# A change to a kernel

A Trainium2 kernel in raw Bass. Each change is traced through the code before it is run; then its result is given, and at the end why.

## The inputs

From the reference program:

~~~python
D_MODEL = 1024
BATCH = 1
SEQ = 1024
DEPTH = 1
D_MIX = D_MODEL
D_A = D_MIX // 2
D_B = D_MIX - D_A
CHUNK = 128
H_A = 4
HD_A = D_A // H_A
H_B = 4
HD_B = D_B // H_B
CONV_W = 31
D_FF = 4 * D_MODEL
IN_COLS = 2 * D_A + 2 * D_B
EPS = 1e-6
DEPTH_2 = 2
N_A_LAYERS = DEPTH_2 // 2
N_B_LAYERS = DEPTH_2 - N_A_LAYERS
QB = 128
DA_HEAD_DIM = 64
DA_HEADS = D_MODEL // (2 * DA_HEAD_DIM)
DA_QK = DA_HEADS * 2 * DA_HEAD_DIM
DA_V = DA_HEADS * 2 * DA_HEAD_DIM
DA_IN = 2 * DA_QK + DA_V + DA_V
LAMBDA_INIT = tuple(0.8 - 0.6 * math.exp(-0.3 * l) for l in range(N_A_LAYERS))
SB_HEAD_DIM = 64
SB_HEADS = D_MODEL // SB_HEAD_DIM
SB_W = SB_HEADS * SB_HEAD_DIM
SB_IN = SB_W + SB_W
ROPE_THETA = 500000.0
ROT_DIM = DA_HEAD_DIM // 4
RMS_EPS = 1e-6
_drawn_inputs = setup_inputs
def setup_inputs(seed=0):
    out = dict(first_inputs(seed))
    for name, value in second_inputs(seed + 1).items():
        if name != "x":
            out[name + "_2"] = value
    return out
def setup_inputs(seed=0):
    import zlib
    import numpy as np
    out = dict(_drawn_inputs(seed))
    spreads = {}
    factors = {'sgu_ln_g': 3.856,
     'sgu_ln_b': 8.0,
     'conv_ln_b': 4.939,
     'a_norm_2': 4.021,
     'a_q_norm_2': 8.0,
     'a_k_norm_2': 8.0,
     'a_lq1_2': 7.542,
     'a_lk1_2': 5.4,
     'a_lk2_2': 4.772,
     'a_subln_2': 6.245,
     'kv_norm_2': 7.005,
     'b_norm_2': 7.102}
    for name, (base, spread) in spreads.items():
        noise = np.random.default_rng([zlib.crc32(name.encode()), seed]).standard_normal(out[name].shape)
        drawn = base * np.exp(spread * noise) if base else spread * noise
        out[name] = __import__('jax').numpy.asarray(drawn.astype(out[name].dtype))
    for name, factor in factors.items():
        out[name] = (out[name] * factor).astype(out[name].dtype)
    return out
~~~

## The kernel

This version passes the check below. Parts that the changes do not touch are left out, as marked.

~~~python
import math
from contextlib import ExitStack
import concourse.bass as bass
from concourse import mybir
F32 = mybir.dt.float32
F16 = mybir.dt.float16
BF16 = mybir.dt.bfloat16
I32 = mybir.dt.int32
ALU = mybir.AluOpType
ACT = mybir.ActivationFunctionType
AX = mybir.AxisListType
P = 128
S = 1024
# ... lines 14 to 42 left out
class Program:
    def __init__(self, engine=None):
        self.engine, self.passed = engine, {}
    def wait_ge(self, sem, value):
        if sem and self.passed.get(sem.name, 0) < value:
            self.passed[sem.name] = value
            if self.engine:
                self.engine.wait_ge(sem, value)
    def matmul(self, *a, **k):
        return self.engine.matmul(*a, **k) if self.engine else Nothing()
    def transpose(self, *a):
        return self.engine.transpose(*a) if self.engine else Nothing()
    def dma_start(self, *a):
        return self.engine.dma_start(*a) if self.engine else Nothing()
    def activation(self, *a, **k):
        return self.engine.activation(*a, **k) if self.engine else Nothing()
    def copy(self, *a):
        return self.engine.copy(*a) if self.engine else Nothing()
    def memset(self, *a):
        return self.engine.memset(*a) if self.engine else Nothing()
    def tensor_copy(self, *a):
        return self.engine.tensor_copy(*a) if self.engine else Nothing()
    def tensor_tensor(self, *a):
        return self.engine.tensor_tensor(*a) if self.engine else Nothing()
    def tensor_scalar(self, *a):
        return self.engine.tensor_scalar(*a) if self.engine else Nothing()
    def scalar_tensor_tensor(self, out, in0, scalar, in1, op0, op1):
        if not self.engine:
            return Nothing()
        return self.engine.scalar_tensor_tensor(out=out, in0=in0, scalar=scalar, in1=in1, op0=op0, op1=op1)
    def tensor_tensor_reduce(self, *a):
        return self.engine.tensor_tensor_reduce(*a) if self.engine else Nothing()
    def tensor_tensor_scan(self, *a):
        return self.engine.tensor_tensor_scan(*a) if self.engine else Nothing()
    def tensor_reduce(self, *a, **k):
        return self.engine.tensor_reduce(*a, **k) if self.engine else Nothing()
    def reciprocal(self, *a):
        return self.engine.reciprocal(*a) if self.engine else Nothing()
    def bn_stats(self, *a):
        return self.engine.bn_stats(*a) if self.engine else Nothing()
    def bn_aggr(self, *a):
        return self.engine.bn_aggr(*a) if self.engine else Nothing()
    def partition_all_reduce(self, *a):
        return self.engine.partition_all_reduce(*a) if self.engine else Nothing()
class Banks:
    def __init__(self, ps):
        self.aps = [ps[:, 512 * i:512 * i + 512] for i in range(8)]
        self.turn, self.place, self.held, self.before, self.emptied = 0, {}, {}, {}, {}
        self.among = range(8)
    def again(self):
        self.turn, self.held = 0, {}
    def take(self, key):
        i = self.among[self.turn % len(self.among)]
        self.turn += 1
        return self.take_at(key, i)
    def take_at(self, key, i):
        self.place[key], self.before[key] = i, self.held.get(i)
        self.held[i] = key
        return self.aps[i]
    def ap(self, key):
        return self.aps[self.place.get(key, 0)]
    def empty(self, keys, signal, *mark):
        up = signal.up(*mark)
        for key in keys:
            self.emptied[key] = signal.last()
        return up
    def free(self, key):
        return self.emptied.get(self.before[key], (None, 0))
TILES = [("w_in", 1024, 0), ("w_in", 1536, 0), ("w_in", 512, 0), ("w_in", 0, 0), ("w_out", 0, 0),
         ("w_out", 512, 0), ("w_ff1", 0, 0), ("w_ff1", 512, 0)]
for _c in range(2, 8):
    TILES += [("w_ff2", None, 512 * (_c - 2)), ("w_ff1", 512 * _c, 0)]
TILES += [("w_ff2", None, 3072), ("w_ff2", None, 3584)]
TILES += [("a_w_in_2", 512 * _c, 0) for _c in range(8)] + [("a_w_out_2", 0, 0), ("a_w_out_2", 512, 0)]
TILES += [("w_kv_2", 512 * _c, 0) for _c in range(4)] + [("b_w_in_2", 512 * _c, 0) for _c in range(4)]
TILES += [("b_w_out_2", 0, 0), ("b_w_out_2", 512, 0)]
UP = [6, 7, 9, 11, 13, 15, 17, 19]
DOWN = [8, 10, 12, 14, 16, 18, 20, 21]
MEASURE, CONVERT = {}, {}
# ... lines 122 to 133 stand in the diff
    if _m:
        MEASURE[_m] = _j
LOW = {(_i, _at + 1): _j for (_i, _at), _j in CONVERT.items() if (_i, _at) != (35, 8) and (_i, _at) != (30, 8)}
LOW[36, 1], LOW[31, 1] = 37, 32
BOUNDED = (24, 25, 26, 27, 30)
def block_kernel(nc, A):
    ctx = ExitStack()
    with ctx:
        def sb(name, shape, dt=F32):
            return ctx.enter_context(nc.sbuf_tensor(name, shape, dt))
        signals = {}
        def sig(name):
            if name not in signals:
                signals[name] = Signal(ctx.enter_context(nc.semaphore("s_" + name)))
            return signals[name]
        R0 = sb("R0", [P, 8192])
        R1 = sb("R1", [P, 8192])
        R2 = sb("R2", [P, 8192])
        R3 = sb("R3", [P, 4096 + 4 * (S + PAD)])
        RG = sb("RG", [P, 16384])
        WS = RG[:, 8192:16384]
        ident = sb("ident", [P, P])
        ones = sb("ones", [P, P])
        OV = sb("OV", [P, 2304])
        lng, lnb = OV[:, 0:512], OV[:, 512:1024]
        sguK = OV[:, 1024:1536].rearrange("p (h t) -> p h t", h=4)
        bias = R3[0:3, 1792:2304]
        bias_part = OV[0:3, 1792:2048].bitcast(BF16)
        bias_parts = OV[0:3, 1536:1792].bitcast(BF16)
        cent = OV[:, 2048:2176]
        taps = OV[:, 2176:2300]
        sqb = OV[:, 1024:1536]
        rp = OV[:, 1536:1792].rearrange("p (a n) -> p a n", a=2)
        rope = OV[:, 1792:2048].rearrange("p (t f) -> p t f", t=NT)
        identb = sb("identb", [P, P], BF16)
        maskb = sb("maskb", [P, P], BF16)
        cols = sb("cols", [P, 60])
        PB = sb("PB", [P, 256])
        qg, kg, subln = PB[:, 0:64], PB[:, 64:128], PB[:, 128:256]
        lamt = sb("lamt", [P, 8])
        st = sb("st", [P, 64])
        rs = sb("rs", [P, 64])
        dg = sb("dg", [P, 4, P])
        mx = sb("mx", [P, 32])
        ls = OV[:, 1792:1920]
        oss2 = sb("oss2", [P, 64])
        scl = sb("scl", [P, 128])
        oss = sb("oss", [P, 16])
        orr = sb("orr", [P, 16])
        epst = sb("epst", [P, 1])
        PS = ctx.enter_context(nc.psum_tensor("PS", [P, 4096], F32))
        banks = Banks(PS)
        xs = nc.dram_tensor("xspill", [P, 8192], F32, kind="Internal").ap()
        xs2 = nc.dram_tensor("xspill2", [P, 8192], F32, kind="Internal").ap()
        HINV = scl[:, 0:6]
        ssc = scl[:, 14:15]
        ksc, zsc, nsc, vsc = (scl[:, 6 + 2 * i:8 + 2 * i] for i in range(4))
        def col(i, n=1):
            return scl[:, i:i + n]
        def w_col(i, j):
            return col(72 + 3 * (i % 4) + j)
        def w_inv(i):
            return col(48 + i % 3)
        def w_scale(i, j=0):
            return col(51 + 2 * (i % 3) + j)
        def tile_slot(i):
            return i % 3 if i < 40 else i - 40
        def w_slot(i):
            s = tile_slot(i)
            return RG[:, 4096 * s + 4096:4096 * s + 8192].bitcast(F16)
        def w_wide(i):
            return TILES[i][1] is None
        def w_half(i, s):
            return w_slot(i)[:, 4096 * s:4096 * s + 4096].rearrange("p (k n) -> p k n", k=4 if w_wide(i) else 8)
        def w_raw(i):
            return RG[:, 12288:16384] if i == 1 else RG[:, 0:4096]
        def w_source(i):
            name, c, rows = TILES[i]
            w = A[name][0] if len(A[name].shape) == 3 else A[name]
            w = w[rows:rows + 512, :] if c is None else w[:, c:c + 512]
# ... lines 214 to 340 left out
        def tensor(e):
# ... lines 342 to 374 left out
            def feed(i, use):
                if CONVERT.get((i, use)) in BOUNDED:
                    bound(CONVERT[i, use])
# ... lines 378 to 506 left out
                    b = banks.take(key)
                    e.wait_ge(*sig("weight").at(i))
                    e.wait_ge(*banks.free(key))
                else:
                    b = banks.ap(key)
                for k in ks:
                    if part:
                        e.wait_ge(*sig("mix_low").at(n, k))
                    else:
                        e.wait_ge(*sig("gated_low").at(n, k - k % 2))
                    for ws, hs in ((0, 0), (0, 1), (1, 0)):
                        mm = e.matmul(b, w_half(i, ws)[:, 4 * part + k, 128 * mi:128 * mi + 128],
                                      MH[part][:, hs, k, cols512(n)],
                                      start=(k == 0 and ws + hs == 0), stop=(k == 3 and ws == 1))
                if 3 in ks:
                    mm.then_inc(*full.up(*key))
                    last_product[i] = key
            centre(0)
            centre(1)
            centre_sums(0)
            convolve(range(4))
            for z, (n, c, mi) in enumerate(out_order):
                if z == 1:
                    centre_sums(1)
                if z == 3:
                    centre_spread(0)
                if z == 4:
                    centre_spread(1)
                if z == 6:
                    centre(2)
                if z == 8:
                    centre_sums(2)
                if z == 11:
                    centre_spread(2)
                out_part(0, n, c, mi)
                if z < 6:
                    convolve(range(4 + 2 * z, 6 + 2 * z))
            for z, (n, c, mi) in enumerate(out_order[:4]):
                if z == 2:
                    centre(3)
                out_part(1, n, c, mi, range(3))
            centre_sums(3)
            centre_spread(3)
            banks.among = range(8)
            for z, (n, c, mi) in enumerate(out_order):
                if z == 10:
                    sums("norm2", 0)
                if z == 11:
                    spread("norm2", 0)
                out_part(1, n, c, mi, range(3, 4) if z < 4 else range(4))
            def up(c):
                for z, (mi, n) in enumerate(half_first):
                    if c == 0 and z == 1:
                        sums("norm2", 1)
                    if c == 0 and z == 2:
                        spread("norm2", 1)
                    product_t(UP[c], mi, n, h_rhs, ("up", c, mi, n), ready=h_ready("norm2", n))
            def down(key):
                _, c, mi, n = key
                e.wait_ge(*sig("f_low").at(c, n))
                product_t(DOWN[c], mi, n, lambda k, n, s: FH[c % 2][:, s, k, cols512(n)], key)
            up(0)
            up(1)
            for c in range(2, 8):
                for key in ff_middle[c]:
                    down(key)
                up(c)
            for key in ff_end[0] + ff_end[1]:
                down(key)
            for j, key in enumerate(ff_end[2]):
                if j == 6:
                    sums("final", 0)
                if j == 8:
                    spread("a_norm_2", 0)
                down(key)
            def qk_turn(u):
                b = banks.take(("qt", u))
                e.wait_ge(*sig("rotated").at(u))
                e.wait_ge(*banks.free(("qt", u)))
                for h in range(4):
# ... lines 587 to 597 stand in the diff
                if u > 2:
# ... lines 599 to 604 stand in the diff
            for t in range(NT):
                if t == 2:
                    bound(30)
                for c in range(2):
                    product_n(28 + c, t, ("gg", t, c))
            def finish_turn(i, g, bank=None):
                b = banks.take(("ot", i, g)) if bank is None else banks.take_at(("ot", i, g), bank)
                e.wait_ge(*sig("o_gated_pool").at(i) if i < 4 or i == 7 else sig("o_gated_dve").at(i))
                e.wait_ge(*banks.free(("ot", i, g)))
                for k in range(4):
                    at = 512 * g + 128 * k
                    mm = e.transpose(b[:, 128 * k:128 * k + 128], GG[:, i, at:at + 128], ident[:, :])
                mm.then_inc(*full.up("ot", i, g))
            e.wait_ge(*sig("constants").at("identity"))
            e.wait_ge(*sig("bank_dve").at("qt", 31))
            def scores(u):
                i, hs = da_groups[u]
                w = width(i)
                for c in range(2):
                    for q in range(0, da_width(u), 512):
                        banks.take_at(("za", u, c, q), da_bank(u, c) + q // 512)
                        e.wait_ge(*banks.free(("za", u, c, q)))
                for x, h in enumerate(hs):
                    z = [da_scores(u, c)[:, w * x:w * x + w] for c in range(2)]
                    for q in range(0, w, 512):
                        n = min(512, w - q)
                        for a, b in ((0, 0), (0, 1), (1, 0)):
                            for c in range(2):
                                pr = slice(64 * c, 64 * c + 64)
                                e.matmul(z[c][:, q:q + n], QT[pr, i, a, h, :], KTt[pr, b, h, q:q + n],
                                         start=(a + b == 0), stop=(a == 1))
                    mm = [e.matmul(z[c][:, w - 128:w], identb[:, :], maskb[:, :], start=False, stop=True,
                                   skip_group_check=True) for c in range(2)]
                for c in range(2):
                    mm[c].then_inc(*full.up("za", u, c))
            def turn_a(v, part):
                if 0 <= v < N and part < len(halves(da_width(v))):
                    s, at, n = halves(da_width(v))[part]
                    b = banks.take_at(("ta", v, s), 6)
                    e.wait_ge(*sig("joined_a").at(v))
                    e.wait_ge(*banks.free(("ta", v, s)))
                    for x in range(0, n, 128):
                        mm = e.transpose(b[:, x:x + 128], EA[v % 4][:, at + x:at + x + 128], ident[:, :])
                    mm.then_inc(*full.up("ta", v, s))
            N = len(da_groups)
            for u in range(N + 3):
                if u < N:
                    scores(u)
                turn_a(u - 2, 0)
                if u >= 3:
                    v = u - 3
                    i, hs = da_groups[v]
                    for x, h in enumerate(hs):
                        if h % 4 == 0:
                            banks.take_at(("pva", i, h // 4), 7)
                            e.wait_ge(*banks.free(("pva", i, h // 4)))
                            e.wait_ge(*sig("bank_act").at("vv", 1, NT - 1))
                        bo = banks.ap(("pva", i, h // 4))
                        for j in range(i + 1):
                            at = width(i) * x + 128 * j
                            e.wait_ge(*sig("turned_a").at(v, at // 512))
                            mm = e.matmul(bo[:, 128 * (h % 4):128 * (h % 4) + 128], AT[v % 2][:, at:at + 128],
                                          VV[:, j, 128 * h:128 * h + 128], start=(j == 0), stop=(j == i))
                    mm.then_inc(*full.up("pva", i, hs[-1]))
                turn_a(u - 2, 1)
                for x in {N: range(4), N + 1: range(4, 8)}.get(u, ()):
                    finish_turn(x // 2, x % 2, x % 6)
            for z, (c, n, mi) in enumerate(ao_order):
                if z in (2, 3):
                    for i in (2 * z, 2 * z + 1):
                        finish_turn(i, 0)
                        finish_turn(i, 1)
                if z == 13:
                    sums("kv_norm_2", 0)
                if z == 14:
                    spread("kv_norm_2", 0)
                e.wait_ge(*sig("bank_dve").at("ot", 4 * n + 3, 1))
                product_t(30 + c, mi, n, h_rhs, ("ao", c, mi, n))
            for c in range(2):
# ... lines 684 to 793 left out
        def vector(e):
# ... lines 795 to 830 left out
            def feed(i, use):
                if (i, use) in LOW:
                    convert_low(LOW[i, use])
                if (i, use) in MEASURE:
                    measure(MEASURE[i, use])
                if (i, use) in CONVERT:
                    factor(CONVERT[i, use])
# ... lines 838 to 1171 left out
            def up(c):
                for z in range(8):
# ... lines 1174 to 1178 left out
                    feed(UP[c], z + 1)
# ... lines 1180 to 1193 left out
            def down(key, use):
                _, c, mi, n = key
                feed(DOWN[c], use)
                if use == 1:
                    scale(DOWN[c], col(59 + c % 2))
                residual(XT, mi, n, key, DOWN[c])
            def final_factors(n):
                c = 4 * n
                e.wait_ge(*sig("final_root").at(n))
                e.reciprocal(rs[:, c:c + 4], st[:, c:c + 4]).then_inc(*step.up())
                e.wait_ge(*step.last())
                e.tensor_tensor(st[:, 16 + c:20 + c], rs[:, c:c + 4], rs[:, c:c + 4], ALU.mult).then_inc(*step.up())
                e.wait_ge(*step.last())
                e.tensor_tensor(st[:, 16 + c:20 + c], st[:, 16 + c:20 + c], banks.ap(("sums", "final", n))[:, 4:8],
                                ALU.mult).then_inc(*banks.empty([("sums", "final", n)], sig("bank_dve"), "final", n))
                e.wait_ge(*sig("final_root2").at(n))
                e.reciprocal(rs[:, 8 + c:12 + c], st[:, 8 + c:12 + c]).then_inc(*step.up())
                e.wait_ge(*step.last())
                e.tensor_tensor(rs[:, 8 + c:12 + c], rs[:, 8 + c:12 + c], rs[:, c:c + 4], ALU.mult).then_inc(*step.up())
            def final_h(n, ks):
                normalize("a_norm_2", n, XT, lambda k: SQF[n][:, k, :], ks)
            def final_x(n, ks):
                e.wait_ge(*full.at("spread", "final_g", n))
                b = banks.ap(("spread", "final_g", n))
                for k in ks:
                    x = XT[:, k, cols512(n)]
                    up_ = banks.empty([("spread", "final_g", n)], sig("final_x"), n, k) if k == 7 else sig("final_x").up(n, k)
                    e.scalar_tensor_tensor(tokens4(x), tokens4(x), gain("final_g", k), tokens4(b), ALU.mult,
                                           ALU.mult).then_inc(*up_)
            up(0)
            split_f(0)
            up(1)
            e.wait_ge(*full.at("spread", "norm2", 1))
            e.tensor_tensor(cols[:, 24:32], cols[:, 24:32], cols[:, 16:24], ALU.mult).then_inc(*sig("final_gains").up())
            for c in range(2, 8):
                for j, key in enumerate(ff_middle[c]):
                    if j == 1:
                        split_f(c - 1)
                    down(key, j + 1)
                up(c)
            for j, key in enumerate(ff_end[0]):
                if j == 1:
                    split_f(7)
                down(key, j + 1)
            for j, key in enumerate(ff_end[1]):
                down(key, j + 1)
            for j, key in enumerate(ff_end[2]):
                if j == 6:
                    final_factors(0)
                    diagonal(("norm2", 1), ("a_norm_2", 0), 8)
                if 8 <= j < 12:
                    final_h(0, range(2 * j - 16, 2 * j - 14))
                down(key, j % 8 + 9)
            g3 = lambda a: a.rearrange("p (g d) -> p g d", g=8)
            def qk_norm(u):
                which, c, t = qk_units[u]
                i, q = 22 + 2 * which + c, qkb(u)
                key = ("qk", u)
                gn = (qg, kg)[which].rearrange("p (o d) -> p o d", o=1).broadcast_to([P, 8, 64])
                if t == 0:
                    h_scale(i, "a_norm_2")
                e.wait_ge(*sig("w_scale").at(i, 0))
                e.wait_ge(*sig("qk_square").at(u))
                e.tensor_reduce(oss[:, 0:8], g3(sqb), AX.X, ALU.add).then_inc(*sig("qk_sum").up(u))
                if u >= 4:
                    e.wait_ge(*full.at("qt", u - 4))
                if u >= 16:
                    e.wait_ge(*sig("spilled").at())
                e.scalar_tensor_tensor(g3(q), g3(banks.ap(key)), w_scale(i), gn, ALU.mult, ALU.mult).then_inc(
                    *banks.empty([key], sig("qk_gain"), u))
                e.wait_ge(*sig("qk_gain").at(u))
                e.wait_ge(*sig("qk_root").at(u))
                e.reciprocal(orr[:, 8:16], orr[:, 0:8]).then_inc(*step.up())
                e.wait_ge(*step.last())
                e.tensor_tensor(g3(q), g3(q), orr[:, 8:16].rearrange("p (g o) -> p g o", o=1).broadcast_to([P, 8, 64]),
                                ALU.mult).then_inc(*sig("qk_scaled").up(u))
            def qk_low(u):
                key = ("qt", u)
                e.wait_ge(*sig("qk_high").at(u))
# ... lines 1273 to 1285 stand in the diff
                    diagonal(("final_g", 0), ("final_g", 1), 4)
                if u in (10, 11):
                    final_x(1, range(4 * u - 40, 4 * u - 36))
                qk_norm(u)
                if u > 2:
                    qk_low(u - 3)
                which, c, t = qk_units[u]
                feed(22 + 2 * which + c, t + 1)
            for c in range(2):
                for t in range(NT):
                    feed(26 + c, t + 1)
                    if c == 0 and t < 3:
                        qk_low(29 + t)
                    if t == 0:
                        h_scale(26 + c, "a_norm_2")
            for t in range(NT):
                if t == 0:
                    h_scale(28, "a_norm_2")
                    h_scale(29, "a_norm_2")
                    measure(30)
                if t == 2:
                    factor(30)
                if t == 3:
                    convert_low(30)
                e.wait_ge(*sig("gg_gain").at(t))
                e.tensor_reduce(col(32 + t), GG[:, t, :], AX.X, ALU.max, apply_absolute_value=True).then_inc(*step.up())
            e.wait_ge(*step.last())
            e.tensor_reduce(col(123), col(32, 8), AX.X, ALU.max).then_inc(*sig("o_peak").up())
            measure(31)
            def finish_tile(i):
                r3 = rs[:, 32 + 8 * (i % 4):40 + 8 * (i % 4)].rearrange("p (h o) -> p h o", o=1).broadcast_to([P, 8, P])
                o3 = GG[:, i, :].rearrange("p (h e) -> p h e", h=8)
                e.wait_ge(*sig("o_rs").at(i // 4))
                e.tensor_tensor(o3, o3, r3, ALU.mult).then_inc(*sig("o_gated_dve").up(i))
            def finish_start(bt4):
                l1, m = l_sum(0, 4 * bt4, 0, 32), oss2[:, 32 * bt4:32 * bt4 + 32]
                e.wait_ge(*sig("exp").at(da_first - 1 if bt4 == 0 else len(da_groups) - 1, 1))
                e.tensor_tensor(l1, l1, l1, ALU.mult).then_inc(*step.up())
                e.wait_ge(*step.last())
                e.wait_ge(*sig("o_sum").at(4 * bt4 + 3, 1))
                e.scalar_tensor_tensor(m, l1, EPS * P, m, ALU.mult, ALU.add).then_inc(*sig("o_mean").up(bt4))
                e.wait_ge(*sig("o_root").at(bt4))
                e.reciprocal(rs[:, 32:64], st[:, 32:64]).then_inc(*sig("o_rs").up(bt4))
            def finish_factor():
                e.wait_ge(*sig("o_top").at())
                e.tensor_scalar(col(124), col(124), math.sqrt(P), None, ALU.mult).then_inc(*step.up())
                e.wait_ge(*step.last())
                power(col(61), col(125), col(124)).then_inc(*sig("o_factor").up())
            def finish_low(i, g):
                key = ("ot", i, g)
                e.wait_ge(*sig("o_high").at(i, g))
                low_half(HT[:, i, 0, 4 * g:4 * g + 4, :], HT[:, i, 1, 4 * g:4 * g + 4, :],
                         banks.ap(key).rearrange("p (k q) -> p k q", k=4), col(125)).then_inc(
                    *banks.empty([key], sig("bank_dve"), *key))
            def top(u, sides):
                n, w = len(da_groups[u][1]), width(da_groups[u][0])
                c, m = sides[0], da_scale(u, sides[0])
                if len(sides) == 2:
                    b = 512 * da_bank(u, 0)
                    z = PS[:, b:b + 1024].rearrange("p (c k) -> p c k", c=2)[:, :, 0:n * w]
                    z = z.rearrange("p c (h k) -> p c h k", h=n)
                    m = mx[:, m:m + 2 * n]
                    out = m.rearrange("p (c h) -> p c h", c=2)
                else:
                    z, m = da_scores(u, c), mx[:, m:m + 1]
                    out = m
                e.wait_ge(*full.at("za", u, sides[-1]))
                e.tensor_reduce(out, z, AX.X, ALU.max, negate=True).then_inc(*step.up())
                e.wait_ge(*step.last())
                e.tensor_scalar(m, m, ssc, None, ALU.mult).then_inc(*sig("top_a").up(u, sides[-1]))
            N = len(da_groups)
            e.wait_ge(*sig("constants").at("ssc"))
            for u in range(N + 4):
                if u < da_first:
                    top(u, (0, 1))
                elif u < N:
                    top(u, (0,))
                    top(u, (1,))
                if 1 <= u < N + 1:
                    v = u - 1
# ... lines 1366 to 1402 left out
            for z, (c, n, mi) in enumerate(ao_order):
# ... lines 1404 to 1417 left out
                feed(30 + c, z % 8 + 1)
                if z >= 14:
                    normalize("kv_norm_2", 0, X3, lambda k: SQ2[:, k, :], range(4 * z - 56, 4 * z - 52))
            for c in range(2):
                for z, (mi, n) in enumerate(half_first if c == 0 else tile_first):
# ... lines 1423 to 1427 left out
                    feed(32 + c, z + 1)
# ... lines 1429 to 1435 left out
            for t in range(NT):
                for c in range(2):
                    feed(34 + c, t + 1)
# ... lines 1439 to 1442 left out
            for c in range(2):
                for z, (mi, n) in enumerate(half_first if c == 0 else tile_first):
                    if c == 0 and z == 0:
                        b_h(1, ("b_norm_2", 0))
                    feed(36 + c, z + 1)
# ... lines 1448 to 1523 left out
        def scalar(e):
# ... lines 1525 to 1537 left out
            def feed(i, use):
                if (i, use) in CONVERT:
                    convert(CONVERT[i, use])
# ... lines 1541 to 1735 left out
                    e.wait_ge(*sig("f_low").at(c - 1, 1))
                else:
                    e.wait_ge(*sig("h_low").at("norm2", 0, 7))
                e.activation(FT[:, mi, cols512(n)], banks.ap(key), ACT.Relu, scale=w_scale(UP[c])).then_inc(
                    *banks.empty([key], sig("bank_act"), *key))
            def up(c):
                for z in range(8):
                    if c == 0 and z == 1:
                        root("norm2", 1)
                    if c == 0 and z in (2, 3):
                        normalize("norm2", 1, lambda k: SQ2n[:, k, :], range(4 * z - 8, 4 * z - 4))
                    feed(UP[c], z + 1)
                    for y in range(z + 1) if c == 0 and z == 3 else [z] if c or z > 3 else []:
                        ff_relu(c, y)
                    if c == 0 and z == 4:
                        total(7)
            def split_f(c):
                e.wait_ge(*sig("ff_factor").at(c))
                e.wait_ge(*(full.at("down", c - 2, 7, 1) if c > 1 else full.at("out", 1, 1, 1, 3)))
                for n in range(2):
                    e.activation(FH[c % 2][:, 0, :, cols512(n)], FT[:, :, cols512(n)], ACT.Copy,
                                 scale=col(114 + c % 2)).then_inc(*sig("f_high").up(c, n))
            def final_roots(n):
                c = 4 * n
                e.wait_ge(*full.at("sums", "final", n))
                e.activation(st[:, c:c + 4], banks.ap(("sums", "final", n))[:, 0:4], ACT.Sqrt, bias=epst[:, 0:1],
                             scale=1.0 / D).then_inc(*sig("final_root").up(n))
                e.wait_ge(*sig("bank_dve").at("final", n))
                e.activation(st[:, 8 + c:12 + c], st[:, 16 + c:20 + c], ACT.Sqrt, bias=epst[:, 0:1],
                             scale=1.0 / D).then_inc(*sig("final_root2").up(n))
            def final_h(n, ks):
                normalize("a_norm_2", n, lambda k: SQF[n][:, k, :], ks, full.at("up", 7, 3, 1))
            up(0)
            split_f(0)
            up(1)
            for c in range(2, 8):
                for j, key in enumerate(ff_middle[c]):
                    if j == 1:
                        split_f(c - 1)
                    feed(DOWN[c - 2], j + 1)
                up(c)
            for j, key in enumerate(ff_end[0]):
                if j == 1:
                    split_f(7)
                feed(DOWN[6], j + 1)
            e.wait_ge(*sig("final_gains").at())
            for j, key in enumerate(ff_end[1]):
                feed(DOWN[7], j + 1)
                square("final", 0, j, XT, sig("bank_dve").at(*key))
            for j, key in enumerate(ff_end[2]):
                if j == 6:
                    final_roots(0)
                if 8 <= j < 12:
                    final_h(0, range(2 * j - 16, 2 * j - 14))
                feed(DOWN[key[1]], j % 8 + 9)
                if j >= 8:
                    square("final", 1, j - 8, XT, sig("bank_dve").at(*key))
            e.wait_ge(*full.at("spread", "mix", 1, 3))
            e.wait_ge(*sig("v_norm").at(NT - 1))
            e.dma_start(rope, A["c_rope"].rearrange("(t p) f -> p t f", p=P)).then_inc(*sig("rope_in").up(by=16))
            def qk_square(u):
                which, c, t = qk_units[u]
                i, key = 22 + 2 * which + c, ("qk", u)
                e.wait_ge(*full.at(*key))
                e.wait_ge(*sig("w_scale").at(i, 0))
                if u:
                    e.wait_ge(*sig("qk_sum").at(u - 1))
                e.activation(sqb, banks.ap(key), ACT.Square, scale=w_scale(i)).then_inc(*sig("qk_square").up(u))
                e.wait_ge(*sig("qk_sum").at(u))
                e.activation(orr[:, 0:8], oss[:, 0:8], ACT.Sqrt, bias=epst[:, 0:1], scale=1.0 / 64).then_inc(
                    *sig("qk_root").up(u))
            def qk_high(u):
                e.wait_ge(*full.at("qt", u))
                which, c, t = qk_units[u]
                if which:
                    e.wait_ge(*sig("h_low").at("a_norm_2", 1, 7))
                e.copy(qk_dst(u, 0), banks.ap(("qt", u)).rearrange("p (h q) -> p h q", h=4)).then_inc(
                    *sig("qk_high").up(u))
            def spill():
                e.wait_ge(*sig("final_x").at(0, 7))
# ... lines 1816 to 1825 stand in the diff
                if u > 2:
                    qk_high(u - 3)
                which, c, t = qk_units[u]
                feed(22 + 2 * which + c, t + 1)
            for c in range(2):
                for t in range(NT):
                    feed(26 + c, t + 1)
                    if c == 0 and t < 3:
                        qk_high(29 + t)
                    e.wait_ge(*sig("spilled").at())
                    e.wait_ge(*full.at("vv", c, t))
                    e.wait_ge(*sig("w_scale").at(26 + c, 0))
                    e.activation(VV[:, t, cols512(c)], banks.ap(("vv", c, t)), ACT.Copy, scale=w_scale(26 + c)).then_inc(
                        *banks.empty([("vv", c, t)], sig("bank_act"), "vv", c, t))
            for t in range(NT):
                if t == 3:
                    convert(30)
                for c in range(2):
                    key = ("gg", t, c)
                    e.wait_ge(*full.at("gg", t, 1))
                    e.wait_ge(*sig("w_scale").at(28 + c, 0))
                    e.activation(GG[:, t, cols512(c)], banks.ap(key), ACT.Silu, scale=w_scale(28 + c)).then_inc(
                        *banks.empty([key], sig("bank_act"), *key))
            def finish_high(i, g):
                key = ("ot", i, g)
                e.wait_ge(*sig("o_factor").at())
                e.wait_ge(*full.at("ot", i, 1))
                e.activation(HT[:, i, 0, 4 * g:4 * g + 4, :], banks.ap(key).rearrange("p (k q) -> p k q", k=4),
                             ACT.Copy, scale=col(125)).then_inc(*sig("o_high").up(i, g))
            def finish_root(bt4):
                e.wait_ge(*sig("o_mean").at(bt4))
                if bt4:
                    e.wait_ge(*sig("o_rs").at(0))
                e.activation(st[:, 32:64], oss2[:, 32 * bt4:32 * bt4 + 32], ACT.Sqrt, scale=1.0 / P).then_inc(*sig("o_root").up(bt4))
            def turned(v, part):
                if 0 <= v < N and part < len(halves(da_width(v))):
                    s, at, n = halves(da_width(v))[part]
                    e.wait_ge(*full.at("ta", v, s))
                    if v >= 2:
                        i, hs = da_groups[v - 2]
                        e.wait_ge(*full.at("pva", i, hs[-1]))
                    e.copy(AT[v % 2][:, at:at + n], banks.ap(("ta", v, s))[:, 0:n]).then_inc(
                        *banks.empty([("ta", v, s)], sig("turned_a"), v, s))
            def exp(u, c):
                i, hs = da_groups[u]
                w = width(i)
                out = EA[u % 4] if c == 0 else E2[u % 3]
                e.wait_ge(*sig("top_a").at(u, c) if u >= da_first else sig("top_a").at(u, 1))
                if c == 0 and u >= 4:
                    e.wait_ge(*full.at("ta", u - 4, halves(da_width(u - 4))[-1][0]))
                if c == 1 and u >= 3:
                    e.wait_ge(*sig("joined_a").at(u - 3))
                held = [("za", u, c, q) for q in range(0, da_width(u), 512)]
                for x, h in enumerate(hs):
                    j = da_scale(u, c, x)
                    ex = e.activation(out[:, w * x:w * x + w], da_scores(u, c)[:, w * x:w * x + w], ACT.Exp,
                                      bias=mx[:, j:j + 1], scale=ssc, accum_out=l_sum(c, i, h))
                ex.then_inc(*banks.empty(held, sig("exp"), u, c))
            N = len(da_groups)
            for u in range(N + 4):
                if u < N:
                    exp(u, 0)
                turned(u - 2, 1)
                if u < N:
                    exp(u, 1)
                if 3 <= u < N + 3 and da_groups[u - 3][1][-1] % 4 == 3:
                    i, hs = da_groups[u - 3]
                    g = hs[-1] // 4
                    bo = banks.ap(("pva", i, g))
                    e.wait_ge(*full.at("pva", i, hs[-1]))
                    if (i, g) != (0, 0):
                        e.wait_ge(*(sig("o_sum").at(i, 0) if g else sig("o_sum").at(i - 1, 1)))
                    e.activation(sqb, bo, ACT.Square).then_inc(*sig("o_square").up(i, g))
                turned(u - 1, 0)
                if u == da_first + 5:
                    finish_root(0)
                for x in {N: range(4), N + 1: range(4, 8)}.get(u, ()):
                    finish_high(x // 2, x % 2)
            finish_root(1)
            convert(31)
            for z, (c, n, mi) in enumerate(ao_order):
# ... lines 1907 to 1913 left out
                feed(30 + c, z % 8 + 1)
# ... lines 1915 to 1917 left out
            for c in range(2):
                for z, (mi, n) in enumerate(half_first if c == 0 else tile_first):
# ... lines 1920 to 1924 left out
                    feed(32 + c, z + 1)
# ... lines 1926 to 1928 left out
            for t in range(NT):
                for c in range(2):
                    feed(34 + c, t + 1)
# ... lines 1932 to 1940 left out
            for c in range(2):
                for z, (mi, n) in enumerate(half_first if c == 0 else tile_first):
# ... lines 1943 to 1945 left out
                    feed(36 + c, z + 1)
# ... lines 1947 to 2007 left out
        def gpsimd(e):
# ... lines 2009 to 2018 left out
            def feed(i, use):
                if (i, use) in MEASURE:
                    measure(MEASURE[i, use])
# ... lines 2022 to 2043 left out
            def up(c):
                for z in range(8):
                    feed(UP[c], z + 1)
# ... lines 2047 to 2050 left out
            for c in range(2, 8):
                for j, key in enumerate(ff_middle[c]):
                    feed(DOWN[c - 2], j + 1)
                up(c)
            for j, key in enumerate(ff_end[0]):
                feed(DOWN[6], j + 1)
            for j, key in enumerate(ff_end[1]):
                feed(DOWN[7], j + 1)
                add_square("final", 0, j)
            for j, key in enumerate(ff_end[2]):
                feed(DOWN[key[1]], j % 8 + 9)
# ... lines 2062 to 2064 left out
            for u, (which, c, t) in enumerate(qk_units):
# ... lines 2066 to 2079 left out
                feed(22 + 2 * which + c, t + 1)
            for c in range(2):
                for t in range(NT):
                    feed(26 + c, t + 1)
# ... lines 2084 to 2101 left out
            for z, (c, n, mi) in enumerate(ao_order):
                add_square("kv_norm_2", n, 4 * c + mi)
                feed(30 + c, z % 8 + 1)
            for c in range(2):
                for z in range(8):
                    feed(32 + c, z + 1)
            for t in range(NT):
                for c in range(2):
                    feed(34 + c, t + 1)
            for c in range(2):
                for z in range(8):
                    feed(36 + c, z + 1)
# ... lines 2114 to 2225 left out
~~~

## The check

Each version is built for the chip and then run in the instruction-level simulator with its race detector on. The run must end, and the outputs must be finite and agree with the reference within bounds. A version can fail by a data race, a semaphore race, a deadlock, NaN or inf, wrong values, a read of memory that it has not written, or a refusal by the build. The simulator fills memory that was never written with NaN and refuses most reads of bytes that still belong to an earlier tile.

## Change 1, to the kernel above

~~~diff
--- before.py
+++ after.py
@@ -122,12 +122,12 @@
 for _i in range(7, 38):
     if _i not in (28, 29):
         MEASURE[_i, 1], CONVERT[_i, 2] = _i + 2, _i + 2
-for _i in (7, 8, 19, 20, 21, 22, 23, 24, 25, 26, 30, 31, 32, 33, 35):
+for _i in (7, 8, 19, 20, 21, 22, 23, 24, 25, 26, 27, 30, 31, 32, 33, 35):
     del MEASURE[_i, 1], CONVERT[_i, 2]
 for _j, _m, _c in ((7, None, (6, 7)), (8, (7, 2), (7, 3)), (9, (7, 6), (7, 7)), (10, (8, 6), (8, 8)),
                    (21, (19, 1), (19, 2)), (22, (19, 6), (20, 1)), (23, (20, 7), (21, 13)),
-                   (24, (22, 6), (23, 5)), (25, (24, 2), (24, 4)), (26, (24, 7), (25, 1)),
-                   (27, (25, 4), (25, 6)), (28, (26, 2), (26, 4)), (32, (30, 7), (30, 8)),
+                   (24, (23, 3), (22, 6)), (25, (23, 7), (24, 2)), (26, (24, 7), (25, 2)),
+                   (27, (25, 7), (26, 2)), (28, (26, 6), (26, 7)), (29, (27, 4), (27, 5)), (32, (30, 7), (30, 8)),
                    (33, (31, 4), (32, 4)), (34, (32, 8), (33, 1)), (35, (33, 5), (33, 6)),
                    (37, (35, 3), (35, 8))):
     CONVERT[_c] = _j
@@ -587,11 +587,11 @@
                     mm = e.transpose(b[:, 128 * h:128 * h + 128], qkb(u)[:, 128 * h:128 * h + 128], ident[:, :])
                 mm.then_inc(*full.up("qt", u))
             for u, (which, c, t) in enumerate(qk_units):
-                if u == 2:
+                if u == 3:
                     sums("final", 1)
-                if u == 3:
+                if u == 4:
                     spread("a_norm_2", 1)
-                if u in (6, 10):
+                if u in (7, 10):
                     spread("final_g", u // 10)
                 feed(22 + 2 * which + c, t + 1)
                 product_n(22 + 2 * which + c, t, ("qk", u), ready=h_ready("a_norm_2", t // 4))
@@ -599,6 +599,7 @@
                     qk_turn(u - 3)
             for c in range(2):
                 for t in range(NT):
+                    feed(26 + c, t + 1)
                     product_n(26 + c, t, ("vv", c, t))
                     if c == 0 and t < 3:
                         qk_turn(29 + t)
@@ -1273,13 +1274,14 @@
                 e.tensor_tensor(qk_dst(u, 1), banks.ap(key).rearrange("p (h q) -> p h q", h=4), qk_dst(u, 0),
                                 ALU.subtract).then_inc(*banks.empty([key], sig("bank_dve"), *key))
             for u in range(32):
-                if u == 2:
+                if u == 3:
                     final_factors(1)
                     diagonal(("a_norm_2", 0), ("a_norm_2", 1), 12)
-                if u == 4:
+                    final_h(1, range(4))
+                if u in (4, 5):
+                    final_h(1, range(2 * u - 4, 2 * u - 2))
+                if u == 5:
                     diagonal(("a_norm_2", 1), ("final_g", 0), 0)
-                if 3 <= u < 7:
-                    final_h(1, range(2 * u - 6, 2 * u - 4))
                 if u in (7, 8):
                     final_x(0, range(4 * u - 28, 4 * u - 24))
                 if u == 8:
@@ -1816,10 +1818,11 @@
                 e.wait_ge(*sig("final_x").at(1, 7))
                 e.dma_start(xs, R1[:, :]).then_inc(*sig("spilled").up(by=16))
             for u in range(32):
-                if u == 2:
+                if u == 3:
                     final_roots(1)
-                if 3 <= u < 7:
-                    final_h(1, range(2 * u - 6, 2 * u - 4))
+                    final_h(1, range(4))
+                if u in (4, 5):
+                    final_h(1, range(2 * u - 4, 2 * u - 2))
                 if u == 12:
                     spill()
                 qk_square(u)
~~~

### Trace

1. Hunks in order.
 - Schedule tables: new `MEASURE`/`CONVERT` keys for tiles 24 to 29. These touch raw buffer `RG[:, 0:4096]`, slots `i % 3`, `w_scale`, `w_inv`, `w_col`. `LOW` follows as convert use plus 1.
 - Tensor, qk loop: `sums("final", 1)` moves to u=3, `spread("a_norm_2", 1)` to u=4, `spread("final_g", 0)` to u=7. Bank rotation shifts.
 - Tensor, vv loop: new `feed(26 + c, t + 1)`.
 - Vector: `final_factors(1)`, its diagonal and `final_h(1, range(4))` at u=3; k 4,5 at u=4; k 6,7 at u=5; the `final_g` 0 diagonal at u=5.
 - Scalar: `final_roots(1)` and the same `final_h` split.

2. Unit order. `qk_units` is left out. The old table measures 24 at (22,6) and converts at (23,5). The new one measures at (23,3) and converts at (22,6). For `which` = 0 that fits t 0-3 of c=0, t 0-3 of c=1, then t 4-7 of each: (23,3) is u=6, (22,6) is u=9, (23,5) is u=12. The old `final_h(1)` ended at u=6, before `qk_norm` of a unit with t>=4, which also fits the first such unit being u=8. For `which` = 1, old (24,7) then (25,1) means whole tiles: 24 is u=16..23 and 25 is u=24..31.

3. Table, tile by tile (measure, convert, low, first use).
 - 24: u=6, u=9, u=10, used at 16.
 - 25: u=14, u=17, u=18, used at 24.
 - 26: u=22, u=25, u=26, used at vv(0,0).
 - 27: u=30, (26,2), (26,3), used at vv(1,0).
 - 28: (26,6), (26,7), (26,8), used at gg.
 - 29: (27,4), (27,5), (27,6), used at gg.
 Every measure follows the previous tile's low conversion, so the single raw buffer can be refilled: 25 at 14 after 10, 26 at 22 after 18, 27 at 30 after 26, 28 at (26,6) after (26,3), 29 at (27,4) after (26,8), and `measure(30)` at gg t=0 after (27,6). The load code is left out.

4. Does a dictionary key collide or survive? The default for `_i` = 27 gave `MEASURE[27, 1]` = 29 and `CONVERT[27, 2]` = 29; 27 is now in the `del` list, and (29, (27,4), (27,5)) replaces it. Keys 22 to 26 were already deleted. No new key repeats another. `LOW` is built by comprehension and gives (22,7), (24,3), (25,3), (26,3), (26,8), (27,6). Closed.

5. Slots. Tile 24 takes slot 0 from 21, finished before the qk loop. 25 takes slot 1 from 22, last used at u=11, converted at 17. 26 takes slot 2 from 23, last u=15. 27 takes slot 0 from 24, last u=23. 28 takes slot 1 from 25, last u=31. 29 takes slot 2 from 26, last vv(0,7), converted at (27,5). `w_scale` shares the same modulus: `h_scale(25, "a_norm_2")` at u=24 overwrites the column of 22, whose scalar reader at u=11 is ordered by `qk_square` before Vector's `qk_norm(11)`. `factor(29)` overwrites the `w_inv` column of 26 later than before, at (27,5) instead of (27,2). `w_col` is modulo 4 and looser. Closed.

6. Does tile 27 get its bound? `BOUNDED` holds 27, and its convert key is now (26,2), in a loop where Tensor formerly had no feed. Without one, Vector's `factor(27)` would lack that product. The added `feed(26 + c, t + 1)` issues `bound(27)` before vv(0,1). Its measure is at u=30 on Vector, not needing vv(0,1). 28 and 29 are not in `BOUNDED`, so the feed does nothing there, and `bound(30)` stays explicit at gg t=2. No double bound.

7. Bank of `bound(27)`, counting one bank per bound. Preceding takes, newest first: qt29, vv00, qt28, qk31, qt27, qk30, qt26, qk29. Bank qk29 is emptied by `qk_norm(29)`, so no cycle. A second bank would be that of qt26, emptied by `qk_low(26)` at Vector u=29. Vector at vv t=1 waits in `factor(27)` after `qk_low(29)`, whose transpose precedes the bound on Tensor. Closed.

8. Vector u=3 is the tightest place. `final_factors(1)` needs sums and `final_root`; Tensor issues sums at u=3 before product 3, and Scalar runs `final_roots(1)` before `qk_square(3)`. Scalar's second root waits for `bank_dve` "final" 1, which Vector raises before it waits for `final_root2`. No cycle.

9. Then Vector `final_h(1, range(4))` needs `spread("a_norm_2", 1)`, now at Tensor u=4. Can Tensor get there while Vector has not reached `qk_norm(3)`? Between lie product 3 and `qk_turn(0)`. Product 3 has t=3, so it needs h of n=0. `qk_turn(0)` waits for `rotated` 0, fed by `qk_scaled` 0 at Vector u=0; the GpSimd lines are left out, but unit 0 is behind it. The diagonal that the spread reads is issued by Vector before `final_h`. Takes before the spread: qt0, qk3, sums, qk2, qk1, qk0, and two down keys. The eighth back is a down bank, already emptied by `residual`. The spread issues; no deadlock.

10. Does Tensor need n=1 h too early? First at u=8; `final_h` finishes at u=5. Each k group is at the same u or earlier than before, so readers of `h_low` "a_norm_2" 1,7 are not starved.

11. `dg` reuse: the `final_g` 0 diagonal at Vector u=5 names `("a_norm_2", 1)` as the spread that must end, issued at Tensor u=4. `spread("final_g", 0)` at u=7 follows, and u // 10 of 7 is still 0. The next diagonal (u=8) waits for that spread, issued before product 7. `final_x(0)` at Vector u=7 needs Tensor past `qk_turn(3)`, whose unit Vector finished at u=3.

12. Banks onward. final_g 0: eighth back is qt0, emptied by `qk_low(0)` at Vector u=3. qk6 takes the sums bank, emptied at u=3. qk7 takes the a_norm_2 spread bank, released by the end of `final_h` at u=5. bound(24) at u=9 takes qt2's, emptied at Vector u=5. final_g 1 at u=10 takes final_g 0's, emptied by `final_x(0, 7)` at Vector u=8. No cycle.

13. Sums are read later: does `qk_norm(2)`, now ahead of them, overwrite the squares? It writes `sqb`-side scratch, `oss`, `orr` and `qkb(2)`. Columns of `rs` and `st` are disjoint from these. The placement of `qkb` and of the squares' sum is left out. `qkb(0)` and `qkb(1)` were already written without Vector waiting for sums, while `qkb(2)` formerly came after. This remains open, with no printed overlap.

14. Weighing: no cycle, no missing producer and no wrong slot appears. The riskiest new access is Vector's wait at u=3 for a spread issued at Tensor u=4; `qk_turn(u - 3)` with unit 0 and the diagonal placed before `final_h` close it. The open item in step 13 leaves a modest data-race risk. The forecast is that the run ends with right values.

Verdict before the run: it passes the check (chance of passing: 85 in 100).

### Result

The version passed the check. It also gave the right result on a Trainium2 chip.

## Why change 1 passed

A near version failed with a data race:

~~~text
PsumBankConflict: PSUM bank conflict (core 0): PE WRITE(PS) and the earlier DVE READ(PS) both use PSUM bank 0, partitions 0-31, and nothing orders them: the earlier instruction is DVE instruction #1029 and engine PE is only synchronized with DVE instructions through #1019.
Prior Instruction I-4474 : DVE TensorScalarPtr out=[dt.float32@scl_set+48:[[128, 128], [1, 1]]] in=[dt.float32@PS_set:[[4096, 128], [1, 1]], 0.000000000000000000000000000001, 0.00006103515625] op0=AluOpType.max reverse0=False op1=AluOpType.mult reverse1=False apply_transpose=False is_tensor_scalar_addr=False is_scalar_tensor_tensor=False is_tensor_tensor_scan=False negate_second_output=False  update:S[s_bank_dve]++1
[cut]
~~~

From that version to this one:

~~~diff
--- before.py
+++ after.py
@@ -600,4 +600,5 @@
             for c in range(2):
                 for t in range(NT):
+                    feed(26 + c, t + 1)
                     product_n(26 + c, t, ("vv", c, t))
                     if c == 0 and t < 3:
~~~

Tile 29 left the default schedule: `CONVERT` now holds 29 at (27, 5), and the old default key (27, 2) is deleted. Tile 27, which had its own entry and converted at (25, 6) in the `qk_units` loop, now converts at (26, 2), inside the `vv` loop. `BOUNDED` contains 27, so Vector's `factor(27)` reads a bound that Tensor must produce. Tensor had no feed in that loop. The added `feed(26 + c, t + 1)` issues `bound(27)` at c=0, t=1, before the product into `("vv", 0, 1)`.

The near version differs only by lacking that line. Nothing then takes a bank for the bound, and `return self.aps[self.place.get(key, 0)]` gives bank 0 for an unplaced key. The message fits: a DVE read at the start of `PS`, and an output at `scl_set+48`, which is `w_inv(27)` = `col(48 + 27 % 3)`. A PE write in bank 0 has no order with it, since PE is synchronized with DVE only through #1019, not #1029. The lines of `factor` are left out, so its identity rests on the operands, and the PE instruction is likely a later product or transpose. The deciding rule comes from the message and the PSUM page of the Trainium skill: two engines on one bank and quadrant must be ordered.

The trace in hindsight. The forecast was right. Step 6 decided it: it named the added feed as the producer of the bound that `factor(27)` needs. It said the factor would "lack that product" without the feed; the near run adds that the read falls on bank 0 and conflicts with PE. Step 7 recounts correctly: the eighth take back is qk29, emptied by `qk_norm(29)`. The takes in steps 9 and 12 also recount. No step that the forecast rests on is false. Step 13 is loose where it says that `qk_norm(2)` writes `sqb`-side scratch: the printed `qk_norm` only reads `sqb`, which Scalar's `qk_square` writes. Steps 2, 7, 9 and 11 lean on left-out lines (`qk_units`, `bound`, the GpSimd rotation, `diagonal`). The clean run settles the doubt of step 13 for the simulator's race detector: no race between `qkb(2)` and the squares' sum was reported. For the chip, the only evidence is its right result.

To carry over. When a table change moves a conversion into another loop, check that every engine with a part in it calls its feed there, above all the one that produces a PSUM operand. A bank lookup with a default turns a missing producer into an unordered access to bank 0.
